# A change to a kernel

A Trainium2 kernel in Tile for eight cores. Each change is traced through the code before it is run; then its result is given, and at the end why.

## The inputs

From the reference program:

~~~python
D_MODEL = 2048
BATCH = 1
SEQ = 256
DEPTH = 2
CHUNK = 64
LEFT_CHUNKS = 8
BAND = (LEFT_CHUNKS + 1) * CHUNK
HEAD_DIM = 128
N_HEADS_TOTAL = D_MODEL // HEAD_DIM
N_HEADS_MEM = 4
N_HEADS_MAIN = N_HEADS_TOTAL - N_HEADS_MEM
W_MAIN = N_HEADS_MAIN * HEAD_DIM
W_MEM = N_HEADS_MEM * HEAD_DIM
N_MEM = 256
D_FF = 4 * D_MODEL
REL_CLIP = 256
Q_BLOCK = 128
N_A = DEPTH // 2
N_B = DEPTH - N_A
EPS = 1e-6
kernel_name = "yoco_chunked_relpos_stickbreaking_memory_block"
_drawn_inputs = setup_float32
def setup_float32(seed: int = 0) -> dict:
    key = jax.random.key(0)
    ks = jax.random.split(key, 16)
    f32 = jnp.float32
    nrm = lambda k, shape, s: jax.random.normal(k, shape, f32) * s
    gain = lambda k, shape: 1.0 + 0.05 * jax.random.normal(k, shape, f32)
    return {
        "x": nrm(ks[0], (BATCH, SEQ, D_MODEL), 1.0),
        "mem": nrm(ks[1], (BATCH, N_MEM, D_MODEL), 1.0),
        "norm_attn": gain(ks[2], (DEPTH, D_MODEL)),
        "norm_mem": gain(ks[3], (DEPTH, D_MODEL)),
        "norm_mlp": gain(ks[4], (DEPTH, D_MODEL)),
        "w_in_a": nrm(ks[5], (N_A, D_MODEL, 3 * W_MAIN + W_MEM), D_MODEL ** -0.5),
        "qk_gain_a": gain(ks[6], (N_A, 2, HEAD_DIM)),
        "rel_bias": nrm(ks[7], (N_A, 2 * REL_CLIP + 1, N_HEADS_MAIN), 0.1),
        "norm_kv": gain(ks[8], (D_MODEL,)),
        "w_kv_shared": nrm(ks[9], (D_MODEL, 2 * W_MAIN), D_MODEL ** -0.5),
        "w_q_b": nrm(ks[10], (N_B, D_MODEL, W_MAIN + W_MEM), D_MODEL ** -0.5),
        "w_mem_kv": nrm(ks[11], (DEPTH, D_MODEL, 2 * W_MEM), D_MODEL ** -0.5),
        "qk_gain_mem": gain(ks[12], (DEPTH, 2, HEAD_DIM)),
        "w_o": nrm(ks[13], (DEPTH, D_MODEL, D_MODEL), D_MODEL ** -0.5),
        "w_mlp_in": nrm(ks[14], (DEPTH, D_MODEL, D_FF), D_MODEL ** -0.5),
        "w_mlp_out": nrm(ks[15], (DEPTH, D_FF, D_MODEL), D_FF ** -0.5),
    }
def setup_float32(seed=0):
    import zlib
    import numpy as np
    out = dict(_drawn_inputs(seed))
    spreads = {}
    factors = {'norm_attn': 3.75,
     'norm_mem': 8.0,
     'qk_gain_a': 5.636,
     'rel_bias': 4.152,
     'norm_kv': 2.882,
     'qk_gain_mem': 8.0}
    for name, (base, spread) in spreads.items():
        noise = np.random.default_rng([zlib.crc32(name.encode()), seed]).standard_normal(out[name].shape)
        drawn = base * np.exp(spread * noise) if base else spread * noise
        out[name] = __import__('jax').numpy.asarray(drawn.astype(out[name].dtype))
    for name, factor in factors.items():
        out[name] = (out[name] * factor).astype(out[name].dtype)
    return out
def setup_inputs():
    return {k: jnp.asarray(v).astype(jnp.bfloat16) for k, v in setup_float32(0).items()}
~~~

## The kernel

This version passes the check below. Parts that the changes do not touch are left out, as marked.

~~~python
import math
import numpy as np
from concourse import mybir
import concourse.bass as bass
ALL = ("core_a", "core_b", "hbm")
RG = [list(range(8))]
NEG = -1.0e30
def input_shard_spec():
    return {
        "norm_mlp": (None, ALL),
        "norm_kv": (ALL,),
        "w_q_b": (None, None, ALL),
        "w_o": (None, None, ALL),
        "w_mlp_in": (None, None, ALL),
        "w_mlp_out": (None, ALL, None),
    }
def kernel(tc, ins, outs):
    nc = tc.nc
    bf = mybir.dt.bfloat16
    f16 = mybir.dt.float16
    f32 = mybir.dt.float32
    A = mybir.ActivationFunctionType
    O = mybir.AluOpType
    X = mybir.AxisListType.X
    V, S, PE, G = nc.vector, nc.scalar, nc.tensor, nc.gpsimd
    out = outs[0][0]
    tab = np.zeros((8, 128, 4), np.float32)
    for c in range(8):
        f = 1.0 if c >= 6 else 0.0
        tab[c, :, 0] = f
        tab[c, :, 1] = 1.0 - f
        tab[c, :, 2] = -(1.0 - f)
        tab[c, :, 3] = -f
    roles = nc.inline_tensor(tab, "roles")
# ... lines 35 to 42 stand in the diff
        tc.psum_pool(name="at", bufs=4) as at,
# ... lines 44 to 129 stand in the diff
        idb = cp.tile([128, 128], bf, name="idb")
        V.tensor_copy(idb[:], idf[:])
        idh = cp.tile([128, 128], f16, name="idh")
        V.tensor_copy(idh[:], idf[:])
        ones = cp.tile([128, 128], f32, name="ones")
        V.memset(ones[:], 1.0)
        cst = cp.tile([128, 4], f32, name="cst")
        V.memset(cst[:, 0:1], 1e-6)
        V.memset(cst[:, 1:2], -0.5 * math.log(128.0))
# ... lines 139 to 145 stand in the diff
            dst = a4(f16, [128, 16, 128], name)
            for j in range(2):
# ... lines 148 to 154 stand in the diff
                        S.activation(dst[:, k, :], ps[:, i, :], A.Copy, scale=gain[:, g0 + k:g0 + k + 1])
                else:
                    V.tensor_tensor(dst[:, j * 8:j * 8 + 8, :], ps[:], gain[:, g0 + j * 8:g0 + j * 8 + 8].unsqueeze(2).to_broadcast([128, 8, 128]), O.mult)
            return dst
        def norm_stats(src_ss, scale, name):
            L = sp.tile([128, 1], f32, name="stL")
            S.activation(L[:], src_ss, A.Ln, scale=scale, bias=EPS)
            r = cp.tile([128, 4], f32, name=name)
            S.activation(r[:, 0:1], L[:], A.Exp, scale=-0.5)
            S.activation(r[:, 1:2], L[:], A.Exp, scale=-1.0, bias=LN128)
            V.tensor_scalar(r[:, 2:3], L[:], -0.5, None, O.mult)
            V.tensor_scalar(r[:, 3:4], r[:, 2:3], LNS, None, O.add)
            return r
# ... lines 168 to 174 stand in the diff
            junk = sp.tile([128, 128], bf, name="junkh")
            for s in range(2):
                S.activation(junk[:], ps[:, s * 128:(s + 1) * 128], A.Square, accum_out=ss[:, s:s + 1])
            return ss
        def head_scale(ss, r2s, lnr):
            L = sp.tile([128, 2], f32, name="hL")
            S.activation(L[:], ss[:], A.Ln, scale=r2s, bias=EPS)
            e = sp.tile([128, 2], f32, name="hE")
            S.activation(e[:], L[:], A.Exp, scale=-0.5, bias=lnr)
            return e
# ... lines 185 to 201 stand in the diff
        G.memset(m0[0:64, 0, 64:128], NEG)
        G.memset(m0[:, 0, 128:256], NEG)
        G.memset(m0[0:64, 1, 192:256], NEG)
        m0f = a4(f32, [128, 2, 256], "m0f")
        V.tensor_scalar(m0f[:], m0[:], F1, None, O.mult)
        bias0 = []
        for b in range(2):
            t = cp.tile([128, 2, 256], bf, name=f"bias0_{b}")
            n = 128 * (b + 1)
            for s in range(2):
                V.scalar_tensor_tensor(t[:, s, 0:n], H[:, s, 0:n][:, ::-1], F1, m0f[:, b, 0:n], O.mult, O.add)
                if b == 0:
                    V.tensor_copy(t[:, s, 128:256], m0f[:, 0, 128:256])
            bias0.append(t)
        m1 = a4(f32, [128, 2, 256], "m1")
        G.memset(m1[:], 0.0)
        for b in range(2):
            G.affine_select(out=m1[:, b, :], in_=m1[:, b, :], compare_op=O.is_gt, fill=NEG, base=128 * b, pattern=[[-1, 256]], channel_multiplier=1)
        mask1 = cp.tile([128, 2, 256], bf, name="mask1")
        V.tensor_scalar(mask1[:], m1[:], F1, None, O.mult)
        def gather(t, n, dt, name, b):
            g = a4(dt, [128, 8, n], name)
            with tc.collective(replica_groups=RG, shared_outs=[g[:]], sems=1, stream=b) as cc:
                (rs,) = cc.sems
                inc = cc.remote_dma_broadcast_einops(g[:], t[:], remote_sem=rs, repeat="R p f -> S p R f")
                cc.wait_inc(rs, inc, acquire=[g[:]])
            return g
        kT = cp.tile([128, 2, 256], f32, name="kT0")
        v0 = cp.tile([128, 2, 256], f16, name="v0")
        kTp = cp.tile([128, 2, 256], f32, name="kTp")
        vp = cp.tile([128, 2, 256], f16, name="vp")
        k1 = cp.tile([128, 2, 256], f32, name="kT1")
# ... lines 234 to 249 stand in the diff
            return kn
# ... lines 251 to 257 stand in the diff
            pT = heads_T(qn)
            qT = sp.tile([128, 2, 128], f32, name="qT")
            S.copy(qT[:], pT[:])
            return qT
        def softmax0(b, qT):
            sc = at.tile([128, 2, 256], f32, name="sc", tag="at")
            for s in range(2):
                PE.matmul(sc[:, s, :], lhsT=idb[:], rhs=bias0[b][:, s, :], start=True, stop=False)
                PE.matmul(sc[:, s, :], lhsT=qT[:, s, :], rhs=kT[:, s, :], start=False, stop=True)
            nm = sp.tile([128, 2], f32, name="nm")
            V.reduce_max(nm[:], sc[:], axis=X, negate=True)
            ex = sp.tile([128, 2, 256], f32, name="ex")
            l = sp.tile([128, 2], f32, name="l")
            for s in range(2):
                S.activation(ex[:, s, :], sc[:, s, :], A.Exp, bias=nm[:, s:s + 1], accum_out=l[:, s:s + 1])
            rl = sp.tile([128, 2], f32, name="rl")
            V.reciprocal(rl[:], l[:])
            P = sp.tile([128, 2, 256], f16, name="P")
            for s in range(2):
                V.tensor_scalar(P[:, s, :], ex[:, s, :], rl[:, s:s + 1], None, O.mult)
            return P
        def probs_T(P):
            ps = at.tile([128, 2, 2, 128], f16, name="psP", tag="at")
            for s in range(2):
                for kb in range(2):
                    PE.transpose(ps[:, s, kb, :], P[:, s, kb * 128:(kb + 1) * 128], idh[:])
            PT = sp.tile([128, 2, 2, 128], f16, name="PT")
            V.tensor_copy(PT[:], ps[:])
            return PT
        def values(l, b, PT):
            py = at.tile([128, 2, 128], f32, name="psY", tag="at")
            for s in range(2):
                for kb in range(2):
                    vt = v0 if l == 0 else (vp if (b == 0 and kb == 1) else v1)
                    PE.matmul(py[:, s, :], lhsT=vt[:, kb, s * 128:(s + 1) * 128], rhs=PT[:, s, kb, :], start=kb == 0, stop=kb == 1)
            y = sp.tile([128, 256], f16, name="y")
            S.copy(y[:], py[:])
            return gather(y, 256, f16, f"yg{l}{b}", b)
        def out_proj(l, b, yg):
            ps = pj.tile([128, 2, 128], f32, name="pswo", tag="pj")
            for j in range(2):
                for k in range(16):
                    PE.matmul(ps[:, j, :], lhsT=wo[l][:, k, j * 128:(j + 1) * 128], rhs=yg[:, k // 2, (k % 2) * 128:(k % 2) * 128 + 128], start=k == 0, stop=k == 15)
            V.tensor_tensor(hT[b][:], hT[b][:], ps[:], O.add)
        def send_h(b, cols, name):
            hg = sp.tile([128, len(cols) * 256], f16, name=f"hg{len(cols)}")
            gs = [a4(f16, [128, 8, 256], f"{name}_{i}") for i in range(len(cols))]
            with tc.collective(replica_groups=RG, shared_outs=[g[:] for g in gs], sems=len(cols), stream=b) as cc:
                for i, c in enumerate(cols):
                    for j in range(2):
                        V.tensor_scalar(hg[:, i * 256 + j * 128:i * 256 + (j + 1) * 128], hT[b][:, j, :], gain[:, c + j:c + j + 1], None, O.mult)
                    inc = cc.remote_dma_broadcast_einops(gs[i][:], hg[:, i * 256:(i + 1) * 256], remote_sem=cc.sems[i], repeat="R p f -> S p R f")
                    cc.wait_inc(cc.sems[i], inc, acquire=[gs[i][:]])
            sq = sp.tile([128, 2, 128], f32, name="sq")
            S.activation(sq[:], hT[b][:], A.Square)
            return gs, sq
        def send_ss(b, sq):
            ps = at.tile([128, 1], f32, name="pss", tag="at")
            for j in range(2):
                PE.matmul(ps[:], lhsT=sq[:, j, :], rhs=ones[:, 0:1], start=j == 0, stop=j == 1)
            st = sp.tile([128, 1], f32, name="sst")
            V.tensor_copy(st[:], ps[:])
            sg = sp.tile([128, 8, 1], f32, name="sg")
            with tc.collective(replica_groups=RG, shared_outs=[sg[:]], sems=1, stream=2 + b) as cc:
                inc = cc.remote_dma_broadcast_einops(sg[:], st[:], remote_sem=cc.sems[0], repeat="R p f -> S p R f")
                cc.wait_inc(cc.sems[0], inc, acquire=[sg[:]])
            ss = sp.tile([128, 1], f32, name="ssr")
            V.reduce_sum(ss[:], sg[:, :, 0], axis=X)
            return ss
        def inv_ms(ss):
            t = sp.tile([128, 1], f32, name="ims")
            V.tensor_scalar(t[:], ss[:], 1.0 / 2048, 1e-6, O.mult, O.add)
# ... lines 330 to 332 left out
        def mlp_in(l, hg, g, q):
            ps = pj.tile([128, 4, 128], f32, name="psin", tag="pj")
            for i in range(4):
                n = q * 4 + i
                w = win[l][n // 2]
                for k in range(16):
                    PE.matmul(ps[:, i, :], lhsT=w[:, k, (n % 2) * 128:(n % 2) * 128 + 128], rhs=hg[:, k // 2, (k % 2) * 128:(k % 2) * 128 + 128], start=k == 0, stop=k == 15)
            r = sp.tile([128, 4, 128], f32, name="relu")
            S.activation(r[:], ps[:], A.Relu)
            V.scalar_tensor_tensor(g[:, q * 4:q * 4 + 4, :], ps[:], 0.0, r[:], O.max, O.mult)
        def mlp_out(l, g, part, q):
            ps = pj.tile([128, 512], f32, name="psou", tag="pj")
            w = wout[l][q]
            if l == 0:
                for i in range(4):
                    for k in range(8):
                        PE.matmul(ps[:, i * 128:(i + 1) * 128], lhsT=w[:, k, i * 128:(i + 1) * 128], rhs=g[:, k, :], start=k == 0, stop=k == 7)
            else:
                for k in range(8):
                    PE.matmul(ps[:], lhsT=g[:, k, :], rhs=w[:, k, :], start=k == 0, stop=k == 7)
            o, p = part[:, 2 * q:2 * q + 2, :], ps[:].rearrange("p (a f) -> p a f", a=2)
            if q % 2 == 0:
                S.copy(o, p)
            else:
                V.tensor_copy(o, p)
        def new_g():
            return sp.tile([128, 8, 128], bf, name="g")
        def new_part():
            return a4(bf, [128, 8, 256], "part")
        def exchange(t, b):
            rc = a4(bf, [128, 8, 256], "rc")
            with tc.collective(replica_groups=RG, shared_outs=[rc[:]], sems=1, stream=b) as cc:
                (rs,) = cc.sems
                inc = cc.remote_dma_broadcast_einops(rc[:], t[:], remote_sem=rs, rearrange="R p S f -> S p R f")
                cc.wait_inc(rs, inc, acquire=[rc[:]])
            return rc
        def partial_sum(rc):
            ps = pj.tile([128, 256], f32, name="psrs", tag="pj")
            for r in range(8):
                PE.matmul(ps[:], lhsT=idb[:], rhs=rc[:, r, :], start=r == 0, stop=r == 7)
            return ps
        def inv_ms_rows(ss):
            r2 = inv_ms(ss)
            dg = sp.tile([128, 128], f32, name="dg")
            V.tensor_scalar(dg[:], idf[:], r2[:], None, O.mult)
            pb = at.tile([128, 128], f32, name="psR", tag="at")
            PE.matmul(pb[:], lhsT=ones[:], rhs=dg[:], start=True, stop=True)
            R2 = sp.tile([128, 128], f32, name="R2")
            V.tensor_copy(R2[:], pb[:])
            return R2
        def add_mlp0(b, rc, R2):
            ps = partial_sum(rc)
            t = sp.tile([128, 2, 128], f32, name="mo")
            V.tensor_tensor(t[:], ps[:].rearrange("p (j t) -> p j t", j=2), R2[:].unsqueeze(1).to_broadcast([128, 2, 128]), O.mult)
            V.tensor_tensor(hT[b][:], hT[b][:], t[:], O.add)
        def kview(g):
# ... lines 389 to 395 stand in the diff
            V.tensor_scalar(rf[:], hr[:, 0:1], F1, None, O.mult)
            V.scalar_tensor_tensor(v1[:, b, :], ps[:, 256:512], rf[:], vp[:, b, :], O.mult, O.add)
            return hr, rf, kn
        def kv1_fin(b, kn):
            pT = heads_T(kn)
# ... lines 401 to 407 stand in the diff
            e2 = sp.tile([128, 2], f32, name="e2")
            V.tensor_scalar(e2[:], e[:], F, rs[:], O.mult, O.add)
            return scaled_heads(ps, e2, gq[1], "qn")
        def stick1(b, qT):
            z = at.tile([128, 2, 256], f32, name="z", tag="at")
            for s in range(2):
                PE.matmul(z[:, s, :], lhsT=idb[:], rhs=mask1[:, b, :], start=True, stop=False)
                if b == 0:
                    PE.matmul(z[:, s, 0:128], lhsT=qT[:, s, :], rhs=k1[:, s, 0:128], start=False, stop=False)
                    PE.matmul(z[:, s, 128:256], lhsT=qT[:, s, :], rhs=kTp[:, s, 128:256], start=False, stop=True)
                else:
                    PE.matmul(z[:, s, :], lhsT=qT[:, s, :], rhs=k1[:, s, :], start=False, stop=True)
            za = sp.tile([128, 2, 256], f32, name="za")
            S.activation(za[:], z[:], A.Abs)
            S.activation(za[:], za[:], A.Exp, scale=-1.0)
            S.activation(za[:], za[:], A.Ln, bias=1.0)
            nm = sp.tile([128, 2], f32, name="nm")
            V.reduce_max(nm[:], z[:], axis=X)
            V.tensor_scalar(nm[:], nm[:], FN, None, O.mult)
            V.scalar_tensor_tensor(za[:], z[:], 0.0, za[:], O.max, O.add)
            Sc = sp.tile([128, 2, 256], f32, name="Sc")
            for s in range(2):
                V.tensor_tensor_scan(Sc[:, s, ::-1], za[:, s, ::-1], za[:, s, ::-1], 0.0, O.add, O.max)
            V.scalar_tensor_tensor(Sc[:], Sc[:], F1N, z[:], O.mult, O.add)
            ex = sp.tile([128, 2, 256], f32, name="ex")
            l = sp.tile([128, 2], f32, name="l")
            for s in range(2):
                S.activation(ex[:, s, :], Sc[:, s, :], A.Exp, bias=nm[:, s:s + 1], accum_out=l[:, s:s + 1])
            V.tensor_scalar(l[:], l[:], 1e-30, None, O.max)
            rl = sp.tile([128, 2], f32, name="rl")
            V.reciprocal(rl[:], l[:])
            V.tensor_scalar(rl[:], rl[:], F, F1, O.mult, O.add)
            P = sp.tile([128, 2, 256], f16, name="P")
            for s in range(2):
                V.tensor_scalar(P[:, s, :], ex[:, s, :], rl[:, s:s + 1], None, O.mult)
            return P
        def h_rows(b):
            ps = at.tile([128, 2, 128], f32, name="psT", tag="at")
            for j in range(2):
                PE.transpose(ps[:, j, :], hT[b][:, j, :], idf[:])
            t = sp.tile([128, 256], f32, name="htok")
            V.tensor_copy(t[:], ps[:])
            return t
        with tc.manual_schedule(engines={mybir.EngineType.PE}):
# ... lines 452 to 472 stand in the diff
                    PE.transpose(ps[:, j, :], xs[:, b, j * 128:(j + 1) * 128], idb[:])
# ... lines 474 to 495 stand in the diff
            rca = exchange(part, 0)
            R2a = inv_ms_rows(ssa)
            g, part = new_g(), new_part()
            mlp_in(0, gb, g, 0)
            R2b = inv_ms_rows(ssb)
            add_mlp0(0, rca, R2a)
# ... lines 502 to 542 stand in the diff
            g, part = new_g(), new_part()
            mlp_in(1, gb, g, 0)
            def finish(b, rc, r2, ht):
                ps = partial_sum(rc)
                o = sp.tile([128, 256], bf, name="o")
                V.scalar_tensor_tensor(o[:], ps[:], r2[:], ht[:], O.mult, O.add)
                og = gather(o, 256, bf, f"og{b}", b)
                nc.sync.dma_start(out=out[b * 128:(b + 1) * 128, :], in_=og[:].rearrange("p r f -> p (r f)"))
            finish(0, rca, r2a, hta)
            mlp_in(1, gb, g, 1)
            for q in range(4):
# ... lines 554 to 557 stand in the diff
~~~

## The check

Each version is built for the chip and then run in the instruction-level simulator with its race detector on. The run must end, and the outputs must be finite and agree with the reference within bounds. A version can fail by a data race, a semaphore race, a deadlock, NaN or inf, wrong values, a read of memory that it has not written, or a refusal by the build. The simulator fills memory that was never written with NaN and refuses most reads of bytes that still belong to an earlier tile. Tile gives a tile its slot at its first write; tiles of one tag take their slots in the order in which the code first writes them, while other ready work may be reordered; a deadlock over slots is found when the kernel is built. The race detector takes semaphore waits and drains, with what follows from them, as order. Queue order serves between TensorE's matmuls and transposes, except in the row-tile case below; on another engine it does not order a compute instruction's write after an earlier compute instruction's read, whatever the distance. It also counts as data races, when nothing orders them, two engines on one PSUM bank and 32-partition quadrant, reads included; two matmuls from different row tiles of one tiling mode into one bank and quadrant; and two Pool instructions in which different Q7 cores both read or both write the same 16 partitions, the cores being counted from each operand's start partition. A wait on an engine's compute instruction covers its earlier compute instructions. Most reads of SBUF or PSUM bytes last written under another tensor's name are refused, padding included.

## Change 1, to the kernel above

~~~diff
--- before.py
+++ after.py
@@ -35,8 +35,7 @@
     scr = nc.dram_tensor("relscr", [2, 520], bf)
     with (
         tc.sbuf_pool(name="cst", bufs=1) as cp,
-        tc.sbuf_pool(name="wq", bufs=1) as wqp,
-        tc.sbuf_pool(name="mw", bufs=8) as mwp,
+        tc.sbuf_pool(name="mw", bufs=12) as mwp,
         tc.sbuf_pool(name="a4", bufs=11) as a4p,
         tc.sbuf_pool(name="sm", bufs=2) as sp,
         tc.psum_pool(name="pj", bufs=4) as pj,
@@ -44,86 +43,122 @@
     ):
         S.preload_act_table_set("natural_log_exp_and_others")
         pid = nc.sync.partition_id()
+        pida = nc.scalar.partition_id()
         main = pid < 6
         memr = pid >= 6
         c6 = (pid % 6) * 256
         c2 = (pid % 2) * 256
         def a4(dt, shape, name):
             return a4p.tile(shape, dt, name=name, tag="a4")
-        sched = tc.manual_schedule(engines={mybir.EngineType.SP})
-        sched.__enter__()
+        order = []
+        def after(i, j, kind):
+            tc.add_manual_dep(i.ins, j.ins.name, mybir.DependencyInfo(kind, mybir.DependencyReason.DATA), reason="load order")
+        def load(dst, src, cond=None):
+            i = nc.sync.dma_start(out=dst, in_=src) if cond is None else nc.sync.dma_start(out=dst, in_=src, cond=cond)
+            if order:
+                after(i, order[-1], mybir.DependencyClass.NoSync)
+            order.append(i)
+            return i
         xin, memin = ins["x"][0], ins["mem"][0]
         s2 = [a4(bf, [128, 2048], f"s2_{b}") for b in range(2)]
         xt = [a4(bf, [128, 2048], f"x_{b}") for b in range(2)]
-        for b in range(2):
-            nc.sync.dma_start(out=s2[b][:], in_=xin[b * 128:(b + 1) * 128, :], cond=main)
-            nc.sync.dma_start(out=s2[b][:], in_=memin[b * 128:(b + 1) * 128, :], cond=memr)
-        for b in range(2):
-            nc.scalar.dma_start(out=xt[b][:], in_=xin[b * 128:(b + 1) * 128, :])
+        pairs = []
+        def need(inst, tile):
+            for t, i in pairs:
+                if t is tile:
+                    after(inst, i, mybir.DependencyClass.Sync)
+        def by_role(eng, tile, dst, src_main, src_mem, conds):
+            i = eng.dma_start(out=dst, in_=src_main, cond=conds[0])
+            j = eng.dma_start(out=dst, in_=src_mem, cond=conds[1])
+            tc.declare_no_dep(j.ins, i.ins, reason="only one of the two writes")
+            pairs.append((tile, i))
+            if eng is nc.sync:
+                if order:
+                    after(i, order[-1], mybir.DependencyClass.NoSync)
+                    after(j, order[-1], mybir.DependencyClass.NoSync)
+                order.append(j)
+        sp_role = (main, memr)
+        act_role = (pida < 6, pida >= 6)
+        na, nm_ = ins["norm_attn"], ins["norm_mem"]
+        def cols(v):
+            return v.rearrange("(k p) -> k p", p=128)
         gst = cp.tile([56, 128], bf, name="gst")
-        na, nm_ = ins["norm_attn"], ins["norm_mem"]
-        nc.scalar.dma_start(out=gst[0:16, :], in_=na[0].rearrange("(k p) -> k p", p=128))
-        nc.scalar.dma_start(out=gst[32:48, :], in_=nm_[1].rearrange("(k p) -> k p", p=128))
-        nc.scalar.dma_start(out=gst[48:52, :], in_=ins["norm_mlp"].rearrange("l (a p) -> (l a) p", p=128))
-        nc.scalar.dma_start(out=gst[52:54, :], in_=ins["norm_kv"].rearrange("(a p) -> a p", p=128))
-        nc.sync.dma_start(out=gst[16:32, :], in_=na[0].rearrange("(k p) -> k p", p=128), cond=main)
-        nc.sync.dma_start(out=gst[16:32, :], in_=nm_[0].rearrange("(k p) -> k p", p=128), cond=memr)
-        nc.sync.dma_start(out=gst[54:56, :], in_=na[1].rearrange("(k p) -> k p", p=128)[bass.ds(pid * 2, 2), :])
+        by_role(S, gst, gst[16:32, :], cols(na[0]), cols(nm_[0]), act_role)
+        S.dma_start(out=gst[0:16, :], in_=cols(na[0]))
+        S.dma_start(out=gst[32:48, :], in_=cols(nm_[1]))
+        S.dma_start(out=gst[48:52, :], in_=ins["norm_mlp"].rearrange("l (a p) -> (l a) p", p=128))
+        S.dma_start(out=gst[52:54, :], in_=cols(ins["norm_kv"]))
+        S.dma_start(out=gst[54:56, :], in_=cols(na[1])[bass.ds(pida * 2, 2), :])
         rol = cp.tile([128, 4], f32, name="rol")
-        nc.sync.dma_start(out=rol[:], in_=roles[bass.ds(pid, 1), :, :].rearrange("a p c -> (a p) c"))
+        S.dma_start(out=rol[:], in_=roles[bass.ds(pida, 1), :, :].rearrange("a p c -> (a p) c"))
         F, F1, F1N, FN = rol[:, 0:1], rol[:, 1:2], rol[:, 2:3], rol[:, 3:4]
+        with nc.allow_non_contiguous_dma(reason="bias columns"):
+            S.dma_start(out=scr[:, 0:513], in_=ins["rel_bias"][0].rearrange("r h -> h r")[bass.ds((pida % 6) * 2, 2), :])
         wia = ins["w_in_a"][0].rearrange("(k p) n -> p k n", p=128)
         wmk = [ins["w_mem_kv"][l].rearrange("(k p) n -> p k n", p=128) for l in range(2)]
         wks = ins["w_kv_shared"].rearrange("(k p) n -> p k n", p=128)
-        def load_kv(t, l):
-            src, ko, vo = (wia, 1536, 3072) if l == 0 else (wks, 0, 1536)
-            for kh in range(2):
-                ks = slice(kh * 8, kh * 8 + 8)
-                nc.sync.dma_start(out=t[:, ks, 0:256], in_=src[:, ks, bass.ds(c6 + ko, 256)], cond=main)
-                nc.sync.dma_start(out=t[:, ks, 0:256], in_=wmk[l][:, ks, bass.ds(c2, 256)], cond=memr)
-                nc.sync.dma_start(out=t[:, ks, 256:512], in_=src[:, ks, bass.ds(c6 + vo, 256)], cond=main)
-                nc.sync.dma_start(out=t[:, ks, 256:512], in_=wmk[l][:, ks, bass.ds(c2 + 512, 256)], cond=memr)
-        wkv0 = wqp.tile([128, 16, 512], bf, name="wkv0", tag="wkv")
-        load_kv(wkv0, 0)
+        def wtile(name, shape=(128, 16, 256)):
+            return mwp.tile(list(shape), bf, name=name, tag="mw")
+        wk0, wv0, wq0 = wtile("wk0"), wtile("wv0"), wtile("wq0")
+        wo, win, wout = {}, {}, {}
+        wo[0] = wtile("wo0")
+        win[0] = [wtile(f"win0_{i}") for i in range(4)]
+        wk1, wv1 = wtile("wk1"), wtile("wv1")
+        paced = []
+        def slow(dst, src):
+            i = load(dst, src)
+            paced.append(i)
+            if len(paced) > 3:
+                after(i, paced[-4], mybir.DependencyClass.Sync)
+        by_role(nc.sync, s2[0], s2[0][:], xin[0:128, :], memin[0:128, :], sp_role)
+        by_role(nc.sync, s2[1], s2[1][:], xin[128:256, :], memin[128:256, :], sp_role)
+        by_role(nc.sync, wk0, wk0[:], wia[:, :, bass.ds(c6 + 1536, 256)], wmk[0][:, :, bass.ds(c2, 256)], sp_role)
+        for b in range(2):
+            load(xt[b][:], xin[b * 128:(b + 1) * 128, :])
+        load(wq0[:], wia[:, :, bass.ds(pid * 256 + (pid // 6) * 3072, 256)])
         gq = [cp.tile([128, 128], bf, name=f"gq{l}") for l in range(2)]
         gk = [cp.tile([128, 128], bf, name=f"gk{l}") for l in range(2)]
         qa, qm = ins["qk_gain_a"], ins["qk_gain_mem"]
         V.memset(gq[1][:], 1.0)
         V.memset(gk[1][:], 1.0)
-        for j, g in enumerate((gq, gk)):
-            nc.sync.dma_start(out=g[0][:], in_=qa[0, j:j + 1, :].partition_broadcast(128), cond=main)
-            for l in range(2):
-                nc.sync.dma_start(out=g[l][:], in_=qm[l, j:j + 1, :].partition_broadcast(128), cond=memr)
-        wq0 = wqp.tile([128, 16, 256], bf, name="wq0", tag="wq")
-        nc.sync.dma_start(out=wq0[:], in_=wia[:, :, bass.ds(pid * 256 + (pid // 6) * 3072, 256)])
-        with nc.allow_non_contiguous_dma(reason="bias columns"):
-            nc.sync.dma_start(out=scr[:, 0:513], in_=ins["rel_bias"][0].rearrange("r h -> h r")[bass.ds((pid % 6) * 2, 2), :])
+        for j, g in enumerate((gk, gq)):
+            by_role(nc.sync, g[0], g[0][:], qa[0, 1 - j:2 - j, :].partition_broadcast(128), qm[0, 1 - j:2 - j, :].partition_broadcast(128), sp_role)
         H = cp.tile([128, 2, 256], bf, name="H")
-        nc.sync.dma_start(out=H[:], in_=bass.AP(scr, 129, [[1, 128], [520, 2], [1, 256]]))
+        load(H[:], bass.AP(scr, 129, [[1, 128], [520, 2], [1, 256]]))
+        by_role(nc.sync, wv0, wv0[:], wia[:, :, bass.ds(c6 + 3072, 256)], wmk[0][:, :, bass.ds(c2 + 512, 256)], sp_role)
         xs = cp.tile([128, 2, 256], bf, name="xs")
-        nc.sync.dma_start(out=xs[:], in_=xin.rearrange("(b p) d -> p b d", p=128)[:, :, bass.ds(pid * 256, 256)])
-        wo, win, wout = {}, {}, {}
-        def load_rest(l):
-            wo[l] = wqp.tile([128, 16, 256], bf, name=f"wo{l}", tag="wo")
-            nc.sync.dma_start(out=wo[l][:], in_=ins["w_o"][l].rearrange("(k p) n -> p k n", p=128))
-            win[l], wout[l] = [], []
+        load(xs[:], xin.rearrange("(b p) d -> p b d", p=128)[:, :, bass.ds(pid * 256, 256)])
+        for j, g in enumerate((gk, gq)):
+            load(g[1][:], qm[1, 1 - j:2 - j, :].partition_broadcast(128), cond=memr)
+        by_role(nc.sync, wk1, wk1[:], wks[:, :, bass.ds(c6, 256)], wmk[1][:, :, bass.ds(c2, 256)], sp_role)
+        by_role(nc.sync, wv1, wv1[:], wks[:, :, bass.ds(c6 + 1536, 256)], wmk[1][:, :, bass.ds(c2 + 512, 256)], sp_role)
+        def load_wo(l):
+            w = ins["w_o"][l].rearrange("(k p) n -> p k n", p=128)
+            for h in range(2):
+                slow(wo[l][:, h * 8:h * 8 + 8, :], w[:, h * 8:h * 8 + 8, :])
+        def load_win(l):
             wi = ins["w_mlp_in"][l].rearrange("(k p) n -> p k n", p=128)
             for i in range(4):
-                t = mwp.tile([128, 16, 256], bf, name=f"win{l}_{i}", tag="mw")
-                nc.sync.dma_start(out=t[:], in_=wi[:, :, i * 256:i * 256 + 256])
-                win[l].append(t)
+                for h in range(2):
+                    slow(win[l][i][:, h * 8:h * 8 + 8, :], wi[:, h * 8:h * 8 + 8, i * 256:i * 256 + 256])
+        def load_wout(l):
             wu = ins["w_mlp_out"][l].rearrange("(k p) n -> p k n", p=128)
             for i in range(4):
-                t = mwp.tile([128, 8, 512], bf, name=f"wout{l}_{i}", tag="mw")
-                nc.sync.dma_start(out=t[:], in_=wu[:, :, i * 512:i * 512 + 512])
-                wout[l].append(t)
-        load_rest(0)
-        wkv1 = wqp.tile([128, 16, 512], bf, name="wkv1", tag="wkv")
-        load_kv(wkv1, 1)
-        wq1 = wqp.tile([128, 16, 256], bf, name="wq1", tag="wq")
-        nc.sync.dma_start(out=wq1[:], in_=ins["w_q_b"][0].rearrange("(k p) n -> p k n", p=128))
-        load_rest(1)
-        sched.__exit__(None, None, None)
+                for h in range(2):
+                    slow(wout[l][i][:, h * 4:h * 4 + 4, :], wu[:, h * 4:h * 4 + 4, i * 512:i * 512 + 512])
+        load_wo(0)
+        load_win(0)
+        wout[0] = [wtile(f"wout0_{i}", (128, 8, 512)) for i in range(4)]
+        load_wout(0)
+        wq1 = wtile("wq1")
+        for h in range(2):
+            slow(wq1[:, h * 8:h * 8 + 8, :], ins["w_q_b"][0].rearrange("(k p) n -> p k n", p=128)[:, h * 8:h * 8 + 8, :])
+        wo[1] = wtile("wo1")
+        load_wo(1)
+        win[1] = [wtile(f"win1_{i}") for i in range(4)]
+        load_win(1)
+        wout[1] = [wtile(f"wout1_{i}", (128, 8, 512)) for i in range(4)]
+        load_wout(1)
         idf = cp.tile([128, 128], f32, name="idf")
         G.memset(idf[:], 0.0)
         G.affine_select(out=idf[:], in_=idf[:], compare_op=O.not_equal, fill=1.0, base=0, pattern=[[-1, 128]], channel_multiplier=1)
@@ -139,7 +174,7 @@
         V.memset(cst[:, 2:3], -math.log(128.0))
         EPS, LNS, LN128 = cst[:, 0:1], cst[:, 1:2], cst[:, 2:3]
         pg = at.tile([128, 56], bf, name="pg", tag="at")
-        PE.transpose(pg[:], gst[:], idb[0:56, 0:56])
+        need(PE.transpose(pg[:], gst[:], idb[0:56, 0:56]), gst)
         gain = cp.tile([128, 56], f32, name="gain")
         V.tensor_copy(gain[:], pg[:])
         def feat_major(src, g0, name, act=()):
@@ -148,7 +183,7 @@
                 ps = pj.tile([128, 8, 128], bf, name="pst", tag="pj")
                 for i in range(8):
                     k = j * 8 + i
-                    PE.transpose(ps[:, i, :], src[:, k * 128:(k + 1) * 128], idb[:])
+                    need(PE.transpose(ps[:, i, :], src[:, k * 128:(k + 1) * 128], idb[:]), src)
                 if j in act:
                     for i in range(8):
                         k = j * 8 + i
@@ -168,7 +203,7 @@
         def row_stats(src, name):
             ss = sp.tile([128, 1], f32, name="ss")
             junk = a4(bf, [128, 2048], "junk")
-            S.activation(junk[:], src, A.Square, accum_out=ss[:])
+            need(S.activation(junk[:], src[:], A.Square, accum_out=ss[:]), src)
             return norm_stats(ss[:], 1.0 / 2048, name)
         def head_ss(ps):
             ss = sp.tile([128, 2], f32, name="hss")
@@ -185,17 +220,18 @@
         def scaled_heads(ps, sc, g, name):
             n = sp.tile([128, 256], f32, name=name)
             for s in range(2):
-                V.scalar_tensor_tensor(n[:, s * 128:(s + 1) * 128], ps[:, s * 128:(s + 1) * 128], sc[:, s:s + 1], g[:], O.mult, O.mult)
+                need(V.scalar_tensor_tensor(n[:, s * 128:(s + 1) * 128], ps[:, s * 128:(s + 1) * 128], sc[:, s:s + 1], g[:], O.mult, O.mult), g)
             return n
         def heads_T(n):
             ps = at.tile([128, 2, 128], f32, name="psT", tag="at")
             for s in range(2):
                 PE.transpose(ps[:, s, :], n[:, s * 128:(s + 1) * 128], idf[:])
             return ps
-        def project(act, w, ncols):
+        def project(act, *ws):
             ps = pj.tile([128, 512], f32, name="pspj", tag="pj")
-            for k in range(16):
-                PE.matmul(ps[:, 0:ncols], lhsT=act[:, k, :], rhs=w[:, k, :], start=k == 0, stop=k == 15)
+            for i, w in enumerate(ws):
+                for k in range(16):
+                    need(PE.matmul(ps[:, i * 256:i * 256 + 256], lhsT=act[:, k, :], rhs=w[:, k, :], start=k == 0, stop=k == 15), w)
             return ps
         m0 = a4(f32, [128, 2, 256], "m0")
         G.memset(m0[:], 0.0)
@@ -234,16 +270,17 @@
         v1 = cp.tile([128, 2, 256], f16, name="v1")
         def blk(t, b):
             return t[:, :, b * 128:(b + 1) * 128]
-        def kv0(b):
-            ps = project(s2T[b], wkv0, 512)
+        def kproj0(b):
+            ps = project(s2T[b], wk0)
             e = head_scale(head_ss(ps), s2r[b][:, 1:2], s2r[b][:, 2:3])
-            kn = scaled_heads(ps, e, gk[0], "kn")
-            V.tensor_scalar(v0[:, b, :], ps[:, 256:512], s2r[b][:, 0:1], None, O.mult)
-            return kn
+            return scaled_heads(ps, e, gk[0], "kn")
+        def vproj0(b):
+            ps = project(s2T[b], wv0)
+            V.tensor_scalar(v0[:, b, :], ps[:, 0:256], s2r[b][:, 0:1], None, O.mult)
         def kv0_fin(b, kn):
             S.copy(blk(kT, b), heads_T(kn)[:])
         def pre(b):
-            ps = project(preT[b], wkv1, 512)
+            ps = project(preT[b], wk1, wv1)
             e = head_scale(head_ss(ps), s2r[b][:, 1:2], s2r[b][:, 2:3])
             kn = scaled_heads(ps, e, gk[1], "kn")
             V.tensor_scalar(vp[:, b, :], ps[:, 256:512], s2r[b][:, 0:1], F, O.mult, O.mult)
@@ -251,7 +288,7 @@
         def pre_fin(b, kn):
             V.tensor_scalar(blk(kTp, b), heads_T(kn)[:], F, None, O.mult)
         def q0(b):
-            ps = project(xT[b], wq0, 256)
+            ps = project(xT[b], wq0)
             e = head_scale(head_ss(ps), xr[b][:, 1:2], xr[b][:, 3:4])
             return scaled_heads(ps, e, gq[0], "qn")
         def q_fin(qn):
@@ -389,7 +426,7 @@
             return g[:].rearrange("p r (j t) -> p (r j) t", j=2)
         def kv1(b, hk, ss):
             hr = norm_stats(ss[:], 1.0 / 2048, f"hr{b}")
-            ps = project(kview(hk), wkv1, 512)
+            ps = project(kview(hk), wk1, wv1)
             kn = sp.tile([128, 256], f32, name="kn")
             V.tensor_scalar(kn[:], ps[:, 0:256], hr[:, 0:1], None, O.mult)
             rf = sp.tile([128, 1], f32, name="rf")
@@ -401,7 +438,7 @@
             for s in range(2):
                 V.scalar_tensor_tensor(k1[:, s, b * 128:(b + 1) * 128], pT[:, s, :], F1, kTp[:, s, b * 128:(b + 1) * 128], O.mult, O.add)
         def q1(b, ha, hr, rf):
-            ps = project(kview(ha), wq1, 256)
+            ps = project(kview(ha), wq1)
             e = head_scale(head_ss(ps), hr[:, 1:2], hr[:, 3:4])
             rs = sp.tile([128, 1], f32, name="rs")
             V.tensor_scalar(rs[:], rf[:], 128.0 ** -0.5, None, O.mult)
@@ -452,21 +489,28 @@
             s2T, s2r, xT, xr, preT, hT = [], [], [], [], [], []
             for b in range(2):
                 s2T.append(feat_major(s2[b], 16, f"s2T{b}", act=(1,)))
-                s2r.append(row_stats(s2[b][:], f"s2r{b}"))
-            kn0 = kv0(0)
-            xT.append(feat_major(xt[0], 0, "xT0"))
-            xr.append(row_stats(xt[0][:], "xr0"))
-            kn1 = kv0(1)
-            xT.append(feat_major(xt[1], 0, "xT1"))
-            xr.append(row_stats(xt[1][:], "xr1"))
+                s2r.append(row_stats(s2[b], f"s2r{b}"))
+            kn0 = kproj0(0)
+            kn1 = kproj0(1)
+            for b in range(2):
+                xT.append(feat_major(xt[b], 0, f"xT{b}"))
+                xr.append(row_stats(xt[b], f"xr{b}"))
             kv0_fin(0, kn0)
             qn0 = q0(0)
             kv0_fin(1, kn1)
             qn1 = q0(1)
             qT0 = q_fin(qn0)
+            vproj0(0)
             P0 = softmax0(0, qT0)
             qT1 = q_fin(qn1)
+            vproj0(1)
             P1 = softmax0(1, qT1)
+            preT.append(feat_major(s2[0], 32, "preT0"))
+            knp0 = pre(0)
+            PT0 = probs_T(P0)
+            yg0 = values(0, 0, PT0)
+            PT1 = probs_T(P1)
+            yg1 = values(0, 1, PT1)
             for b in range(2):
                 ps = at.tile([128, 2, 128], bf, name="psx", tag="at")
                 for j in range(2):
@@ -474,22 +518,18 @@
                 t = cp.tile([128, 2, 128], f32, name=f"hT{b}")
                 V.tensor_copy(t[:], ps[:])
                 hT.append(t)
-            preT.append(feat_major(s2[0], 32, "preT0"))
-            PT0 = probs_T(P0)
-            yg0 = values(0, 0, PT0)
-            PT1 = probs_T(P1)
-            yg1 = values(0, 1, PT1)
             preT.append(feat_major(s2[1], 32, "preT1"))
-            knp0 = pre(0)
+            pre_fin(0, knp0)
             out_proj(0, 0, yg0)
             (ga,), sqa = send_h(0, [48], "hm00")
             out_proj(0, 1, yg1)
             (gb,), sqb = send_h(1, [48], "hm01")
-            pre_fin(0, knp0)
+            knp1 = pre(1)
             ssa = send_ss(0, sqa)
+            ssb = send_ss(1, sqb)
+            pre_fin(1, knp1)
             g, part = new_g(), new_part()
             mlp_in(0, ga, g, 0)
-            ssb = send_ss(1, sqb)
             mlp_in(0, ga, g, 1)
             for q in range(4):
                 mlp_out(0, g, part, q)
@@ -502,41 +542,43 @@
             (ha, hk), sqa = send_h(0, [54, 52], "ha0")
             mlp_in(0, gb, g, 1)
             ssa = send_ss(0, sqa)
-            for q in range(4):
-                mlp_out(0, g, part, q)
-            rcb = exchange(part, 1)
+            mlp_out(0, g, part, 0)
             hra, rfa, kna = kv1(0, hk, ssa)
             qna = q1(0, ha, hra, rfa)
+            kv1_fin(0, kna)
+            mlp_out(0, g, part, 1)
+            qTa = q_fin(qna)
+            Pa = stick1(0, qTa)
+            mlp_out(0, g, part, 2)
+            mlp_out(0, g, part, 3)
+            rcb = exchange(part, 1)
+            PTa = probs_T(Pa)
+            yga = values(1, 0, PTa)
             add_mlp0(1, rcb, R2b)
             (hab, hkb), sqb = send_h(1, [54, 52], "ha1")
-            knp1 = pre(1)
-            kv1_fin(0, kna)
-            qTa = q_fin(qna)
             ssb = send_ss(1, sqb)
-            pre_fin(1, knp1)
-            Pa = stick1(0, qTa)
+            out_proj(1, 0, yga)
+            (ga,), sqa = send_h(0, [50], "hm10")
+            hta = h_rows(0)
             hrb, rfb, knb = kv1(1, hkb, ssb)
             qnb = q1(1, hab, hrb, rfb)
+            ssa = send_ss(0, sqa)
             kv1_fin(1, knb)
             qTb = q_fin(qnb)
-            PTa = probs_T(Pa)
-            yga = values(1, 0, PTa)
+            g, part = new_g(), new_part()
+            mlp_in(1, ga, g, 0)
             Pb = stick1(1, qTb)
-            out_proj(1, 0, yga)
-            (ga,), sqa = send_h(0, [50], "hm10")
-            ssa = send_ss(0, sqa)
-            hta = h_rows(0)
+            mlp_in(1, ga, g, 1)
             PTb = probs_T(Pb)
             ygb = values(1, 1, PTb)
-            g, part = new_g(), new_part()
-            mlp_in(1, ga, g, 0)
+            mlp_out(1, g, part, 0)
+            mlp_out(1, g, part, 1)
             out_proj(1, 1, ygb)
             (gb,), sqb = send_h(1, [50], "hm11")
-            mlp_in(1, ga, g, 1)
+            mlp_out(1, g, part, 2)
             ssb = send_ss(1, sqb)
             htb = h_rows(1)
-            for q in range(4):
-                mlp_out(1, g, part, q)
+            mlp_out(1, g, part, 3)
             rca = exchange(part, 0)
             r2a = inv_ms(ssa)
             r2b = inv_ms(ssb)
@@ -554,4 +596,3 @@
                 mlp_out(1, g, part, q)
             rcb = exchange(part, 1)
             finish(1, rcb, r2b, htb)
-        tc.downgrade_cond_exclusive_waw()
~~~

### Trace

1. Hunks, in order.
   - Pools: `wq` goes, `mw` has 12 buffers.
   - Loads: `pida` added; the SP manual schedule is replaced by `order` edges and `by_role` pairs; small loads move to ACT; `wkv0`/`wkv1` are split into `wk0, wv0, wk1, wv1`, all under tag `mw`; late loads are paced.
   - `need(...)` goes on the transposes, `row_stats`, `scaled_heads` and `project`.
   - `project` takes several weights, 256 columns each, into one `pj` bank.
   - `kv0` is split into `kproj0` and `vproj0`; the PE program is reordered; `downgrade_cond_exclusive_waw` is removed.

2. Space. `wqp` held wkv at 16 KiB, wq at 8 KiB and wo at 8 KiB per partition, so 32 KiB. `mw` grows from 8 x 8 KiB = 64 to 12 x 8 KiB = 96. The total stays at 96 KiB. `wtile(..., (128, 8, 512))` is also 8192 bytes. No growth.

3. `by_role`: can a reader run before the write that really happens? `j` is declared independent of `i`, so the automatic edge of a reader may reach only `j`. The tiles passed are gst, s2[0], s2[1], wk0, gk[0], gq[0], wv0, wk1 and wv1.
   - gst: read only by `need(PE.transpose(pg...), gst)`.
   - s2: read by `feat_major`, including the preT calls, and by `row_stats(s2[b], ...)`. Both wrap the access, and the tile object itself is passed, so `t is tile` holds.
   - weights: read only in `project`, wrapped on all 16 matmuls.
   - gk[0], gq[0]: read only in `scaled_heads`, wrapped.
   `need` adds a Sync edge to `i`, and `j` is the last writer that the tracker sees. Each of the nine tiles is covered on a main core and on a memory core alike.

4. Does dropping the pair edge spoil a write against an older one? gk[0] and gq[0] have no memset; only index 1 has one, and its `load(g[1][:], ..., cond=memr)` carries no declaration, so memset before DMA stays an ordinary tracked edge. The other gst DMAs cover rows 0:16, 32:48, 48:52, 52:54 and 54:56, disjoint from 16:32, and together they fill all 56 rows.

5. Reuse of a pair's slot: could a late `i` or `j` land in the next tile? A release depends on all accessors, and the readers of the pair waited for both. The first writer of `wout0_2` in wk0's slot therefore comes after the last kproj0 matmul.

6. `mw` slots, in first-write order: wk0, wq0, wv0, wk1, wv1, wo0, win0_0..3 (10), wout0_0, wout0_1 (12).
   - wout0_2, wout0_3 and wq1 need three releases: wk0 after `kproj0(1)`, wq0 after `q0(1)`, wv0 after `vproj0(1)`.
   - wo1 takes wo0's slot after `out_proj(0, 1)`, and is used in `out_proj(1, 0)`.
   - win1_0..3 take the win0 slots after `mlp_in(0, gb, g, 0)` and `mlp_in(0, gb, g, 1)`, and are used later in `mlp_in(1, ga, g, 0)` and `mlp_in(1, ga, g, 1)`.
   - wout1_0..3 take the wout0 slots after the second set of `mlp_out(0, ...)`, which ends before `exchange(part, 1)`; layer 1's mlp_out follows. wk1, wv1 and wq1 may stay live until `kv1(1)` and `q1(1)`.
   Twelve tiles are wanted and twelve are released in time, so no cycle.

7. Pacing: `after(i, paced[-4], Sync)` points three loads back, always to an earlier load. `H` waits for the `scr` write, now issued from ACT, while H is read on SP. Queue position would not order these, as the Trainium skill states for dependent DMAs; the order must come from the tracked DRAM dependence. In the former code the two stood on one SP queue, which does not order them either, and that version was free of races, so the tracker covers `scr`. The read stays in elements 129 to 511, inside the 513 written.

8. `a4` slots (11, 4 KiB each): s2_0, s2_1, x_0, x_1, m0, m0f, m1, s2T0, junk, s2T1, junk fill eleven. xT0 is the twelfth and takes m0, m1 or a junk, whose users need only `rol` or the finished Square. The next junk, xT1 and junk follow likewise. preT0, yg00 and yg01 come after s2T, x and xT have fallen free. Mid-program live tiles, such as part, rcb, ha, hk, hab, hkb and yga, stay below eleven.

9. `project` with two weights: the second group's `start=True` clears the bits of the whole bank. Does that damage columns 0:256? The Trainium skill's PSUM page says that bits and not data are cleared, and group one ended at k = 15 before group two begins. Columns 0:256 keep their sums. `vproj0` reads 0:256, `pre` and `kv1` read 256:512: consistent.

10. Role data. k columns c6+1536 and v columns c6+3072 in w_in_a; c2 and c2+512 in w_mem_kv; c6 and c6+1536 in w_kv_shared: the same as `load_kv`. Gains: `(gk, gq)` with `1 - j` gives gk row 1 and gq row 0, as before.

11. Reordered PE program: is anything read too early?
   - `softmax0(0)` reads all of kT; both `kv0_fin` precede it.
   - `values(0, 0)` reads both v0 blocks; both `vproj0` precede it.
   - `out_proj(0, 0)` adds into hT[0]; hT is now made after `values`, still ahead.
   - `stick1(0)` reads `kTp[:, s, 128:256]`; `pre_fin(1, knp1)` now runs before the first mlp_in. `values(1, 0)` reads v1 block 0 from `kv1(0)` and vp block 1 from `pre(1)`.
   - `kv1(1, hkb, ssb)` uses ssb before it is replaced; `ssa` for hm10 is made after kv1(0) used the old one. `hta` follows `out_proj(1, 0)`, `htb` follows `out_proj(1, 1)`.
   All hold.

12. Two-buffer tags. kn: kn0, kn1, then knp0 after both kv0_fin, knp1 after `pre_fin(0, knp0)` or beside it, kna later. ssr, sq, g, P and qT have at most two live. `pj`: kproj0's two banks wait for gk[0], which arrives on SP without needing PE, while pst turns over the other two. `at` results leave through V or S with no later PE work.

13. Collectives: stream 0 keeps yg, hm, exchange, ha, yg, hm, exchange, og; stream 1 the same; `send_ss` stays on 2 + b. All cores run one order, and no new remote transfer or wait is added.

14. Weighing. No fault found. The riskiest new access is the read of a role tile after `declare_no_dep`; it is closed by `after(inst, i, mybir.DependencyClass.Sync)` in `need`, present at every reader. What remains open is builder behaviour around manual edges and conditional DMAs issued from ACT. The forecast is a pass.

Verdict before the run: it passes the check (chance of passing: 77 in 100).

### Result

The version passed the check.

## Why change 1 passed

A near version failed with a data race:

~~~text
concourse.bass_interp.WorkerRaceCondition: Worker process crashed during simulation: 1 (exit code 1), 3 (exit code 1), 4 (exit code 1), 6 (exit code 1)
Worker 1 raised bass_rust.RaceCondition: Single-core race (core 0)
READ(s2_1_118) without proper synchronization with prior op WRITE(s2_1_118) that updates DMAHW6_88 to 16, but this READ only waited on DMAHW6_88 >= 0. The prior op is SDMA packets on HWDGE queue of SP (qSPDynamicHW) engines 0,1,2,3,4,5,6,7,8,9,10,11,12,13,14,15 (#1 on engine 0).
[cut]
~~~

From that version to this one (the hunks that bear on the fault; 5 others are left out):

~~~diff
--- before.py
+++ after.py
@@ -63,8 +63,14 @@
         s2 = [a4(bf, [128, 2048], f"s2_{b}") for b in range(2)]
         xt = [a4(bf, [128, 2048], f"x_{b}") for b in range(2)]
-        def by_role(eng, dst, src_main, src_mem, conds):
+        pairs = []
+        def need(inst, tile):
+            for t, i in pairs:
+                if t is tile:
+                    after(inst, i, mybir.DependencyClass.Sync)
+        def by_role(eng, tile, dst, src_main, src_mem, conds):
             i = eng.dma_start(out=dst, in_=src_main, cond=conds[0])
             j = eng.dma_start(out=dst, in_=src_mem, cond=conds[1])
             tc.declare_no_dep(j.ins, i.ins, reason="only one of the two writes")
+            pairs.append((tile, i))
             if eng is nc.sync:
                 if order:
@@ -105,7 +111,7 @@
             if len(paced) > 3:
                 after(i, paced[-4], mybir.DependencyClass.Sync)
-        by_role(nc.sync, s2[0][:], xin[0:128, :], memin[0:128, :], sp_role)
-        by_role(nc.sync, s2[1][:], xin[128:256, :], memin[128:256, :], sp_role)
-        by_role(nc.sync, wk0[:], wia[:, :, bass.ds(c6 + 1536, 256)], wmk[0][:, :, bass.ds(c2, 256)], sp_role)
+        by_role(nc.sync, s2[0], s2[0][:], xin[0:128, :], memin[0:128, :], sp_role)
+        by_role(nc.sync, s2[1], s2[1][:], xin[128:256, :], memin[128:256, :], sp_role)
+        by_role(nc.sync, wk0, wk0[:], wia[:, :, bass.ds(c6 + 1536, 256)], wmk[0][:, :, bass.ds(c2, 256)], sp_role)
         for b in range(2):
             load(xt[b][:], xin[b * 128:(b + 1) * 128, :])
@@ -178,5 +184,5 @@
                 for i in range(8):
                     k = j * 8 + i
-                    PE.transpose(ps[:, i, :], src[:, k * 128:(k + 1) * 128], idb[:])
+                    need(PE.transpose(ps[:, i, :], src[:, k * 128:(k + 1) * 128], idb[:]), src)
                 if j in act:
                     for i in range(8):
@@ -198,5 +204,5 @@
             ss = sp.tile([128, 1], f32, name="ss")
             junk = a4(bf, [128, 2048], "junk")
-            S.activation(junk[:], src, A.Square, accum_out=ss[:])
+            need(S.activation(junk[:], src[:], A.Square, accum_out=ss[:]), src)
             return norm_stats(ss[:], 1.0 / 2048, name)
         def head_ss(ps):
@@ -484,10 +490,10 @@
             for b in range(2):
                 s2T.append(feat_major(s2[b], 16, f"s2T{b}", act=(1,)))
-                s2r.append(row_stats(s2[b][:], f"s2r{b}"))
+                s2r.append(row_stats(s2[b], f"s2r{b}"))
             kn0 = kproj0(0)
             kn1 = kproj0(1)
             for b in range(2):
                 xT.append(feat_major(xt[b], 0, f"xT{b}"))
-                xr.append(row_stats(xt[b][:], f"xr{b}"))
+                xr.append(row_stats(xt[b], f"xr{b}"))
             kv0_fin(0, kn0)
             qn0 = q0(0)
~~~

The likeliest break was the pair inside `by_role`. `tc.declare_no_dep(j.ins, i.ins, ...)` cuts the edge from the memory-role DMA back to the main-role DMA, so a reader's tracked wait on `j` no longer brings `i` with it.

The line that restores it is `after(inst, i, mybir.DependencyClass.Sync)` in `need`. It stands at every reader of the nine paired tiles: both uses of `s2` in `feat_major` and `row_stats`, the `gst` transpose, `scaled_heads`, and every matmul in `project`.

The near version had the same `declare_no_dep` but no `pairs` and no `need`. Its message shows the loss: a READ of `s2_1_118`, raised by worker 1 and labelled core 0, a `main` core under either number, "only waited on DMAHW6_88 >= 0" although the SP write takes that semaphore to 16. That write is likely `i`. The reader is likely a transpose in `feat_major` or the Square in `row_stats`; the message does not name it.

In the kernel before the change that declaration did not exist. The pairs there stood under the SP manual schedule, with `tc.downgrade_cond_exclusive_waw()` at the end, whose inner working is not printed.

The deciding rule, from the code and the message: where `declare_no_dep` has cut the edge between the two DMAs of a pair, a reader must be ordered after both. The DMA skill page agrees that only the full semaphore count means the data has landed. A chip run is not run.

The trace in hindsight. The forecast was right. Step 3 decided it: it asked whether a reader's automatic edge might reach only `j`, then found `need` at the readers of all nine paired tiles. The near version's race confirms that suspicion.

The recounts agree: 96 KiB before and after in step 2, twelve later `mw` tiles against twelve releases in step 6, and elements 129 to 511 in step 7.

Two steps rest on inference. Step 7 concludes from the former version that the tracker covers `scr`, and step 8 says the later `a4` tiles stay below eleven, naming seven as examples without a full count. The pass settles the first for the simulator only; of the second it shows that the build found no deadlock over slots, and it answers step 14's doubt about manual edges and conditional DMAs issued from ACT for this kernel.

To carry over. When a change declares two conditional DMAs into one tile independent, check that every reader of that tile gets a synchronising edge to both of them, not only to the one written last.
